# Moving the splitting and parking of the output-projection weights into the retention and value-projection phases, with related scheduling pins and a new matmul order in the attention value product

A Trainium2 kernel in Tile, reviewed for correctness before it was run.

## The reference

~~~python
import math
import jax, jax.numpy as jnp
from jax import lax
import numpy as np
D_MODEL = 1024
BATCH = 1
SEQ = 1024
DEPTH = 1
FOX_HEAD_DIM = 64
FOX_HEADS = (D_MODEL // 2) // FOX_HEAD_DIM
FOX_WIDTH = FOX_HEADS * FOX_HEAD_DIM
RET_HEAD_DIM = 128
RET_HEADS = (D_MODEL - FOX_WIDTH) // RET_HEAD_DIM
RET_WIDTH = RET_HEADS * RET_HEAD_DIM
MIX_WIDTH = FOX_WIDTH + RET_WIDTH
D_FF = 256 * int(math.ceil(8 * D_MODEL / 3 / 256))
CONV_WIDTH = 3
Q_BLOCK = 128
RET_CHUNK = 128
ROPE_BASE = 10000.0
LN_EPS = 1e-5
GN_EPS = 1e-6
ALPHA = (2 * DEPTH) ** 0.25
BETA = (8 * DEPTH) ** -0.25
IN_SIZES = [FOX_WIDTH, FOX_WIDTH, FOX_WIDTH, FOX_HEADS,
            RET_WIDTH, RET_WIDTH, RET_WIDTH, RET_WIDTH]
IN_COLS = sum(IN_SIZES)
IN_SPLITS = [int(v) for v in np.cumsum(IN_SIZES)[:-1]]
kernel_name = "fox_retnet_hymba_deepnorm_adaln_layer"
def layer_norm(x, g, b):
    xf = x.astype(jnp.float32)
    mu = jnp.mean(xf, axis=-1, keepdims=True)
    var = jnp.mean(jnp.square(xf - mu), axis=-1, keepdims=True)
    y = (xf - mu) * lax.rsqrt(var + LN_EPS)
    return (y * g + b).astype(x.dtype)
def forgetting_attention(q, k, v, log_f):
    B, S, H, Dh = q.shape
    nb = S // Q_BLOCK
    scale = Dh ** -0.5
    cum = jnp.cumsum(log_f.astype(jnp.float32), axis=1).transpose(0, 2, 1)
    kh = k.transpose(0, 2, 1, 3)
    vh = v.transpose(0, 2, 1, 3)
    qb = q.reshape(B, nb, Q_BLOCK, H, Dh).transpose(1, 0, 3, 2, 4)
    cb = cum.reshape(B, H, nb, Q_BLOCK).transpose(2, 0, 1, 3)
    key_pos = jnp.arange(S)
    def block(args):
        qi, ci, start = args
        s = jnp.einsum('bhqd,bhkd->bhqk', qi, kh,
                       preferred_element_type=jnp.float32) * scale
        s = s + ci[..., None] - cum[:, :, None, :]
        q_pos = start + jnp.arange(Q_BLOCK)
        s = jnp.where(key_pos[None, :] <= q_pos[:, None], s, -jnp.inf)
        p = jax.nn.softmax(s, axis=-1)
        return jnp.einsum('bhqk,bhkd->bhqd', p.astype(vh.dtype), vh)
    out = lax.map(block, (qb, cb, jnp.arange(nb) * Q_BLOCK))
    return out.transpose(1, 0, 3, 2, 4).reshape(B, S, H * Dh)
def rotate_half(x):
    x1, x2 = jnp.split(x, 2, axis=-1)
    return jnp.concatenate([-x2, x1], axis=-1)
def retention(q, k, v, g):
    B, S, H, dk = q.shape
    dv = v.shape[-1]
    C = RET_CHUNK
    nc = S // C
    dt = q.dtype
    pos = jnp.arange(S, dtype=jnp.float32)
    inv_freq = ROPE_BASE ** (-jnp.arange(0, dk, 2, dtype=jnp.float32) / dk)
    ang = pos[:, None] * inv_freq[None, :]
    ang = jnp.concatenate([ang, ang], axis=-1)
    cos = jnp.cos(ang)[None, :, None, :].astype(dt)
    sin = jnp.sin(ang)[None, :, None, :].astype(dt)
    q = q * cos + rotate_half(q) * sin
    k = (k * cos + rotate_half(k) * sin) * (dk ** -0.5)
    log_gamma = jnp.log1p(-jnp.exp2(-5.0 - jnp.arange(H, dtype=jnp.float32)))
    idx = jnp.arange(C, dtype=jnp.float32)
    diff = idx[:, None] - idx[None, :]
    inner = jnp.where(diff[None] >= 0,
                      jnp.exp(jnp.maximum(diff, 0.0)[None] * log_gamma[:, None, None]),
                      0.0).astype(dt)
    xi = jnp.exp((idx[None, :] + 1.0) * log_gamma[:, None]).astype(dt)
    zeta = jnp.exp((C - 1.0 - idx[None, :]) * log_gamma[:, None]).astype(dt)
    g_chunk = jnp.exp(C * log_gamma).astype(dt)
    def to_chunks(t):
        return t.reshape(B, nc, C, H, t.shape[-1]).transpose(1, 0, 3, 2, 4)
    qc, kc, vc = to_chunks(q), to_chunks(k), to_chunks(v)
    def step(R, xs):
        qi, ki, vi = xs
        s = jnp.einsum('bhnd,bhmd->bhnm', qi, ki) * inner[None]
        o = (jnp.einsum('bhnm,bhmv->bhnv', s, vi)
             + jnp.einsum('bhnd,bhdv->bhnv', qi, R) * xi[None, :, :, None])
        R = (R * g_chunk[None, :, None, None]
             + jnp.einsum('bhmd,bhmv->bhdv', ki * zeta[None, :, :, None], vi))
        return R, o
    R0 = jnp.zeros((B, H, dk, dv), dt)
    _, o = lax.scan(step, R0, (qc, kc, vc))
    o = o.transpose(1, 0, 3, 2, 4).reshape(B, S, H, dv)
    of = o.astype(jnp.float32)
    mu = jnp.mean(of, axis=-1, keepdims=True)
    var = jnp.mean(jnp.square(of - mu), axis=-1, keepdims=True)
    o = ((of - mu) * lax.rsqrt(var + GN_EPS)).astype(dt).reshape(B, S, H * dv)
    return jax.nn.silu(g) * o
def causal_depthwise_conv(u, w, b):
    S = u.shape[1]
    up = jnp.pad(u, ((0, 0), (CONV_WIDTH - 1, 0), (0, 0)))
    y = b
    for i in range(CONV_WIDTH):
        y = y + up[:, i:i + S, :] * w[i]
    return y
def setup_inputs(seed: int = 0) -> dict:
    key = jax.random.key(seed)
    ks = jax.random.split(key, 16)
    f32 = jnp.float32
    x = jax.random.normal(ks[0], (BATCH, SEQ, D_MODEL), f32)
    c = jax.random.normal(ks[1], (BATCH, D_MODEL), f32)
    w_ada = jax.random.normal(ks[2], (DEPTH, D_MODEL, 6 * D_MODEL), f32) * D_MODEL ** -0.5
    b_ada = 0.01 * jax.random.normal(ks[3], (DEPTH, 6 * D_MODEL), f32)
    col_scale = np.ones((IN_COLS,), np.float32)
    fv0 = 2 * FOX_WIDTH
    col_scale[fv0:fv0 + FOX_WIDTH] = BETA
    rv0 = 3 * FOX_WIDTH + FOX_HEADS + 2 * RET_WIDTH
    col_scale[rv0:rv0 + RET_WIDTH] = BETA
    w_in = (jax.random.normal(ks[4], (DEPTH, D_MODEL, IN_COLS), f32)
            * D_MODEL ** -0.5 * jnp.asarray(col_scale))
    b_f = 2.0 + 0.1 * jax.random.normal(ks[5], (DEPTH, FOX_HEADS), f32)
    w_out = jax.random.normal(ks[6], (DEPTH, MIX_WIDTH, D_MODEL), f32) * MIX_WIDTH ** -0.5 * BETA
    ln1_g = 1.0 + 0.02 * jax.random.normal(ks[7], (DEPTH, D_MODEL), f32)
    ln1_b = 0.02 * jax.random.normal(ks[8], (DEPTH, D_MODEL), f32)
    w_up = jax.random.normal(ks[9], (DEPTH, D_MODEL, 2 * D_FF), f32) * D_MODEL ** -0.5 * BETA
    conv_w = jax.random.normal(ks[10], (DEPTH, CONV_WIDTH, 2 * D_FF), f32) * CONV_WIDTH ** -0.5
    conv_b = 0.02 * jax.random.normal(ks[11], (DEPTH, 2 * D_FF), f32)
    w_down = jax.random.normal(ks[12], (DEPTH, D_FF, D_MODEL), f32) * D_FF ** -0.5 * BETA
    ln2_g = 1.0 + 0.02 * jax.random.normal(ks[13], (DEPTH, D_MODEL), f32)
    ln2_b = 0.02 * jax.random.normal(ks[14], (DEPTH, D_MODEL), f32)
    return {"x": x, "c": c, "w_ada": w_ada, "b_ada": b_ada, "w_in": w_in,
            "b_f": b_f, "w_out": w_out, "ln1_g": ln1_g, "ln1_b": ln1_b,
            "w_up": w_up, "conv_w": conv_w, "conv_b": conv_b, "w_down": w_down,
            "ln2_g": ln2_g, "ln2_b": ln2_b}
def reference(x, c, w_ada, b_ada, w_in, b_f, w_out, ln1_g, ln1_b,
              w_up, conv_w, conv_b, w_down, ln2_g, ln2_b):
    B, S, D = x.shape
    for l in range(DEPTH):
        mod = jax.nn.silu(c) @ w_ada[l] + b_ada[l]
        sh1, sc1, g1, sh2, sc2, g2 = jnp.split(mod[:, None, :], 6, axis=-1)
        h = x * (1.0 + sc1) + sh1
        proj = h @ w_in[l]
        fq, fk, fv, ff, rq, rk, rv, rg = jnp.split(proj, IN_SPLITS, axis=-1)
        log_f = jax.nn.log_sigmoid(ff + b_f[l])
        fox = forgetting_attention(
            fq.reshape(B, S, FOX_HEADS, FOX_HEAD_DIM),
            fk.reshape(B, S, FOX_HEADS, FOX_HEAD_DIM),
            fv.reshape(B, S, FOX_HEADS, FOX_HEAD_DIM), log_f)
        ret = retention(
            rq.reshape(B, S, RET_HEADS, RET_HEAD_DIM),
            rk.reshape(B, S, RET_HEADS, RET_HEAD_DIM),
            rv.reshape(B, S, RET_HEADS, RET_HEAD_DIM), rg)
        mix = jnp.concatenate([fox, ret], axis=-1) @ w_out[l]
        x = layer_norm(ALPHA * x + g1 * mix, ln1_g[l], ln1_b[l])
        h = x * (1.0 + sc2) + sh2
        u = causal_depthwise_conv(h @ w_up[l], conv_w[l], conv_b[l])
        a, bv = jnp.split(u, 2, axis=-1)
        y = (jax.nn.gelu(a, approximate=False) * bv) @ w_down[l]
        x = layer_norm(ALPHA * x + g2 * y, ln2_g[l], ln2_b[l])
    return x
_drawn_inputs = setup_inputs
def setup_inputs(seed=0):
    import zlib
    import numpy as np
    out = dict(_drawn_inputs(seed))
    spreads = {}
    factors = {'b_ada': 8.0,
     'b_f': 64.0,
     'ln1_g': 7.872,
     'ln1_b': 8.283,
     'conv_b': 8.0,
     'ln2_g': 7.517,
     'ln2_b': 7.871}
    for name, (base, spread) in spreads.items():
        noise = np.random.default_rng([zlib.crc32(name.encode()), seed]).standard_normal(out[name].shape)
        drawn = base * np.exp(spread * noise) if base else spread * noise
        out[name] = __import__('jax').numpy.asarray(drawn.astype(out[name].dtype))
    for name, factor in factors.items():
        out[name] = (out[name] * factor).astype(out[name].dtype)
    return out
~~~

## The kernel before

This version passed the check below.

Parts that the change does not touch are left out, as marked.

~~~python
from contextlib import ExitStack
import concourse.bass as bass
import concourse.tile as tile
from concourse import mybir
from concourse.masks import make_identity
from concourse._compat import with_exitstack
F32 = mybir.dt.float32
F32R = mybir.dt.float32r
BF16 = mybir.dt.bfloat16
I32 = mybir.dt.int32
AF = mybir.ActivationFunctionType
ALU = mybir.AluOpType
P = 128
S = 1024
D = 1024
NT = S // P
ND = D // P
FH = 8
RH = 4
DFF = 2816
NFF = DFF // P
ALPHA = 2.0 ** 0.25
LN_EPS = 1e-5
GN_EPS = 1e-6
BIG = 1e30
# ... lines 26 to 48 left out
):
    nc = tc.nc
    PS = bass.MemoryType.PSUM
    gp = ctx.enter_context(tc.tile_pool(name="gp", bufs=1))
    cp = ctx.enter_context(tc.tile_pool(name="cp", bufs=1))
    sp = ctx.enter_context(tc.tile_pool(name="sp", bufs=1))
    dp = ctx.enter_context(tc.tile_pool(name="dp", bufs=1, space=bass.MemoryType.DRAM))
    NB = {"H": 16, "VM": 10, "R": 4, "X": 16, "S": 3, "T": 4}
    def slot(tag, shape, dtype, name, padded=None):
        return gp.tile(shape, dtype, tag=tag, bufs=NB[tag], name=name, padded_shape=padded)
    def tmp(shape, dtype, name):
        return sp.tile(shape, dtype, tag="T", bufs=4, name=name, padded_shape=[P, 512])
    def small(shape, name):
        return sp.tile(shape, F32, tag="s", bufs=24, name=name)
# ... lines 63 to 66 left out
    ident = cp.tile([P, P], F32, tag="ident", name="ident")
    make_identity(nc, ident)
    epsc = cp.tile([P, 1], F32, tag="epsc", name="epsc")
    nc.vector.memset(epsc, LN_EPS)
    ones = cp.tile([P, P], F32, tag="ones", name="ones")
    nc.vector.memset(ones, 1.0)
    tri = cp.tile([P, P], F32, tag="tri", name="tri")
# ... lines 74 to 78 left out
    cb = cp.tile([P, 7, ND], F32, tag="cb", name="cb")
    nc.sync.dma_start(cb, cb_cols)
    bcol = cb[:, 1:7, :]
    cs = cp.tile([P, ND], F32, tag="cs", name="cs")
# ... lines 83 to 87 left out
    mod2 = cp.tile([P, 2, ND], F32, tag="mod2", name="mod2")
# ... lines 89 to 106 left out
    ps = ctx.enter_context(tc.tile_pool(name="ps", bufs=1, space=PS))
    def bank2(name):
        return ps.tile([P, 1024], F32, tag="A", bufs=2, name=name)
    def bank(name):
        return ps.tile([P, 512], F32, tag="B", bufs=4, name=name)
# ... lines 112 to 114 left out
    def queued(key, fn, *args, **kw):
        if key in order:
            with tc.issue_after(order[key].ins):
                order[key] = fn(*args, **kw)
        else:
            order[key] = fn(*args, **kw)
    gates = dp.tile([2, D], F32, tag="gates", name="gates")
    gcol = cp.tile([P, 2, ND], F32, tag="gcol", name="gcol")
# ... lines 123 to 132 left out
    def ret_w(h, j, raw):
        tag = "X" if h % 2 == 0 else "VM"
        w = slot(tag, [P, 2, 512], F32R, f"wr{h}_{j}")
        nc.scalar.copy(w[:, 0, :], raw)
        nc.gpsimd.tensor_tensor(out=w[:, 1, :], in0=raw, in1=f(w[:, 0, :]), op=ALU.subtract)
        return w
    def ret_load(h, j, ws):
# ... lines 140 to 143 left out
    def three(pt, ahi, alo, whi, wlo, start, stop, mm=nc.tensor.matmul):
        mm(pt, ahi, whi, start=start, stop=False)
        mm(pt, ahi, wlo, start=False, stop=False)
        mm(pt, alo, whi, start=False, stop=stop)
    def in_turn(*args, **kw):
        queued("PE", nc.tensor.matmul, *args, **kw)
    def vec(fn, **kw):
        return queued("DVE", fn, **kw)
    def vec_scalar(**kw):
        vec(nc.vector.tensor_scalar, **kw)
    def vec_tensor(**kw):
        vec(nc.vector.tensor_tensor, **kw)
    def turn(*args):
        queued("PE", nc.tensor.transpose, *args)
    blk = tc.block(name='r', schedule_with_timeline_sim=True)
    blk.__enter__()
    csp = [bank2(f"csp{q}")[:, :512] for q in range(2)]
    fa = [bank2(f"fa{i}") for i in range(2)]
    first = [fa[0][:, :512], fa[0][:, 512:], fa[1][:, :512], fa[1][:, 512:]]
    first += [bank(f"fb{i}") for i in range(3)]
    w0 = []
    mod1 = cp.tile([P, ND, 2], F32, tag="mod1", name="mod1")
    hs = {}
    def ret_consts():
        tr = slot("S", [P, 2, NT, 64], F32, "trig")
        queued("SP", nc.sync.dma_start, tr, trig)
        rc = cp.tile([P, 3, RH], F32, tag="rc", name="rc")
        queued("SP", nc.sync.dma_start, rc, rcols)
        w1_load(2)
        dec = slot("S", [P, RH, P], F32, "dec")
        queued("SP", nc.sync.dma_start, dec, decay)
        w1_load(3)
        bfb = cp.tile([P, FH], F32, tag="bfb", name="bfb")
        queued("SP", nc.sync.dma_start, bfb, bcast_rows(b_f, FH))
        lnc = cp.tile([P, 2, ND], F32, tag="lnc", name="lnc")
        queued("SP", nc.sync.dma_start, lnc, ln1_cols)
        cw = cp.tile([P, 2 * NFF, 4], F32, tag="cw", name="cw")
        return tr, dec, rc, bfb, lnc, cw
    def h_cuts(j):
        return [slice(0, 512), slice(512, S)] if j < 2 else [slice(0, S)]
    def h_load(j):
        if j >= ND:
            return
        a = [slot("VM", [P, D], F32, f"ada1_{j}_{k}") for k in range(2)]
        for k in range(2):
            queued("SP", nc.sync.dma_start, a[k], ada1[j, k])
        raw = slot("R", [P, 512], F32, f"wrr0_{j}")
        queued("SP", nc.sync.dma_start, raw, w_ret[0, :, j, :])
        xt = slot("VM" if j % 2 else "S", [P, S], F32, f"xt{j}")
        for sl in h_cuts(j):
            queued("SP", nc.sync.dma_start, xt[:, sl], xT[j * P:(j + 1) * P, sl])
        hs[j] = (a, raw, xt)
    def h_cast(j):
        w = slot("X", [P, 2, 512], F32R, f"wr0_{j}")
        queued("ACT", nc.scalar.copy, w[:, 0, :], hs[j][1])
        w0.append(w)
    def h_sum(j, i):
        a, out, first = hs[j][0][i], mod1[:, j, i:i + 1], bcol[:, i, j:j + 1]
        queued("DVE", nc.vector.tensor_tensor_reduce, **row_sum(a, slice(0, D), out, first))
# ... lines 203 to 208 left out
    def cond_copy(pcs, q):
        dst = csb[:, 512 * q:512 * q + 512]
        if q == 0:
            queued("ACT", nc.scalar.copy, dst, pcs[q])
        else:
            queued("DVE", nc.vector.tensor_copy, dst, pcs[q])
    def h_low(j):
        raw, w = hs[j][1], w0[j]
        queued("DVE", nc.vector.tensor_tensor,
               out=w[:, 1, :], in0=raw, in1=f(w[:, 0, :]), op=ALU.subtract)
    def h_mod(j):
        xt = hs[j][2]
# ... lines 221 to 233 left out
    def h_lo(j, part=0):
# ... lines 235 to 237 left out
        queued("DVE", nc.vector.tensor_tensor, out=hlo[j][:, sl], in0=hs[j][2][:, sl],
               in1=f(hhi[j][:, sl]), op=ALU.subtract)
    def keep_on(n):
        for _ in range(n):
# ... lines 242 to 316 left out
    mixR = dp.tile([RH, P, S], F32, tag="mixR", name="mixR")
# ... lines 318 to 353 left out
    def ret_a(h, c, st):
# ... lines 355 to 361 left out
        if c < NT - 1:
            kz = sp.tile([P, P], F32, tag="kz", bufs=2, name=f"kz{h}_{c}")
            nc.scalar.activation(kz, row[:, P:2 * P], AF.Copy, scale=rc[:, 0, h:h + 1])
            st["kz"] = kz
    def ret_b(h, c, st):
# ... lines 367 to 372 left out
        sT = sp.tile([P, P], F32, tag="sT", bufs=3, name=f"sT{h}_{c}")
        vec(nc.vector.tensor_tensor, out=sT, in0=pS[:, 0:128], in1=dec[:, h, :], op=ALU.mult)
        st["sT", c] = sT
        if c < NT - 1:
            R = sp.tile([P, P], F32, tag="Rs", bufs=3, name=f"R{h}_{c}")
            if c == 0:
                vec(nc.vector.tensor_copy, out=R, in_=pS[:, 128:256])
            else:
                vec(nc.vector.scalar_tensor_tensor, out=R, in0=st["R"][-1], scalar=rc[:, 1, h:h + 1], in1=pS[:, 128:256],
                    op0=ALU.mult, op1=ALU.add,
                )
            st["R"].append(R)
    def ret_c(h, c, st):
# ... lines 386 to 393 left out
        bs = small([P, 6], f"bs{h}_{c}")
        vec(nc.vector.bn_stats, out=bs, in_=po[:, 0:128])
        nc.scalar.copy(q, po[:, 0:128])
        vec(nc.vector.bn_aggr, out=st["mv"][:, c, :], in_=bs)
    def ret_swish(h, c, st):
        row = st["st"][c // 2][:, c % 2, :]
        k, g = row[:, P:2 * P], row[:, 3 * P:4 * P]
        nc.scalar.activation(k, g, AF.Tanh, scale=0.5)
        vec(nc.vector.scalar_tensor_tensor, out=g, in0=k, scalar=1.0, in1=g, op0=ALU.add, op1=ALU.mult
        )
    def ret_norm(h, part, st):
        if part == 0:
            t, r = small([P, NT], f"gt{h}"), small([P, NT], f"gr{h}")
            vec(nc.vector.tensor_scalar, out=t, in0=st["mv"][:, :, 1], scalar1=rc[:, 2, h:h + 1],
                scalar2=None, op0=ALU.mult)
            vec(nc.vector.tensor_scalar, out=t, in0=t, scalar1=rc[:, 2, h:h + 1], scalar2=GN_EPS,
                op0=ALU.mult, op1=ALU.add)
            st["root"] = [r, t, small([P, NT], f"wg{h}")]
# ... lines 412 to 415 left out
        for _ in range(2):
            root_step(r, t, w, NT, vec_scalar, vec_tensor)
        vec(nc.vector.tensor_scalar, out=r, in0=r, scalar1=rc[:, 2, h:h + 1], scalar2=0.5,
            op0=ALU.mult, op1=ALU.mult)
        mr = small([P, NT], f"mr{h}")
        vec(nc.vector.scalar_tensor_tensor, out=mr, in0=st["mv"][:, :, 0], scalar=-1.0, in1=r,
            op0=ALU.mult, op1=ALU.mult)
        st["r"], st["mr"] = r, mr
    def ret_gate(h, c, st):
        row = st["st"][c // 2][:, c % 2, :]
        o, g = row[:, 0:P], row[:, 3 * P:4 * P]
        with tc.issue_after(turned["last"].ins):
            nc.scalar.activation(o, o, AF.Identity, scale=st["r"][:, c:c + 1],
                                 bias=st["mr"][:, c:c + 1])
        nc.gpsimd.tensor_tensor(out=o, in0=o, in1=g, op=ALU.mult)
    def ret_out(h, half, st):
        pt = bank(f"py{h}_{half}")
        for i in range(4):
            c = half * 4 + i
            turn(
                pt[:, i * P:(i + 1) * P], st["st"][c // 2][:, c % 2, 0:P], ident
            )
        for q in range(2):
            yt = tmp([P, 256], F32, f"yt{h}_{half}_{q}")
            nc.scalar.copy(yt, pt[:, q * 256:(q + 1) * 256])
            s0 = half * 512 + q * 256
            nc.sync.dma_start(mixR[h, :, s0:s0 + 256], yt)
    wv = []
    def v_load(j):
        for i in range(2):
            raw = slot("R", [P, 520], F32, f"wvr{j + i}")
            nc.sync.dma_start(raw, w_v[:, j + i, :])
            w = slot("X", [P, 2, 520], F32R, f"wv{j + i}", [P, 2, 576])
            nc.scalar.copy(w[:, 0, :], raw)
            eng = nc.vector if j == ND - 2 else nc.gpsimd
            eng.tensor_tensor(
                out=w[:, 1, :], in0=raw, in1=f(w[:, 0, :]), op=ALU.subtract
            )
            wv.append(w)
    sts = []
    def ret_state(h):
        st = [slot("X", [P, 2, 512], F32, f"rst{h}_{i}") for i in range(4)]
        sts.append({
            "st": st,
            "mv": sp.tile([P, NT, 2], F32, tag="mv", bufs=2, name=f"mv{h}"),
            "R": [],
# ... lines 462 to 465 left out
    def at(t, fn, h, c):
        todo.setdefault(t, []).append((fn, h, c))
    for n in range(RH * NT):
        h, c = divmod(n, NT)
        ta = max(2 * n + A0, 2 * NT - 1 + (5 * n + 3) // 4)
        tb = ta + 1
        t_c = tb + 2
# ... lines 473 to 476 left out
        at(t_c + 1, ret_swish, h, c)
    for h in range(RH):
        t = max(2 * NT * (h + 1) + N0, ends[h] + 1)
        for q in range(2):
            at(t + q, ret_norm, h, q)
# ... lines 482 to 485 left out
    RANK = (ret_c, ret_b, ret_a, ret_swish, ret_gate, ret_norm, ret_out)
    def emit(t):
        for fn, h, c in sorted(todo.pop(t, []), key=lambda e: RANK.index(e[0])):
            fn(h, c, sts[h])
    def mod_load(n):
        m, j = divmod(n, ND)
        if m < 4:
            mst["next"] = slot("R", [P, D], F32, f"ada2_{m}_{j}")
            nc.sync.dma_start(mst["next"], ada2[m, j])
    def mod_rows(m):
        pt = bank(f"gT{m}")
        turn(pt[:ND, :P], gcol[:, m, :], ident)
        row = tmp([ND, P], F32, f"grow{m}")
        nc.scalar.copy(row, pt[:ND, :P])
        nc.sync.dma_start(gates[m:m + 1, :].rearrange("o (j p) -> (o j) p", p=P), row)
    def mod_piece():
        n = mst.get("n", 0)
        m, j = divmod(n, ND)
        if m < 4:
            a = mst["next"]
            mod_load(n + 1)
            mod_part(m, j, a)
            mst["n"] = n + 1
    ret_state(0)
    for c in range(7):
        ret_rows(0, c, first[c], sts[0])
        if c < 3:
            ret_spin(c, sts[0])
    w1_cast(3)
    for k in (6, 7):
        w1_low(k)
    ws, nws = w0, [w for w, _ in w1]
    for m in range(NT - 1, RH * NT):
        h, c = divmod(m, NT)
        if c == 0:
            ret_state(h)
            ws, nws = nws, []
        pt = ret_proj(h, c, ws, 0, None)
        emit(2 * m)
        if m < NT:
            ret_spin(3, sts[0])
            ret_spin(4, sts[0])
        ret_proj(h, c, ws, 1, pt)
        ret_rows(h, c, pt, sts[h])
        emit(2 * m + 1)
        if m < NT:
            ret_spin(5, sts[0])
            ret_spin(6, sts[0])
        ret_spin(c, sts[h])
        if m >= NT + 2:
            mod_piece()
        if m > 2 * NT and c == 1:
            mod_piece()
        if m == NT + 1:
            mod_load(0)
        if 0 < h < RH - 1 and 3 <= c < 7:
            ret_load(h + 1, 2 * (c - 3), nws)
        if h == RH - 1 and 2 <= c < 6:
            v_load(2 * (c - 2))
    wraw, pins, ones_ = {}, {}, {}
    NC = 64 + 3
    def fox_consts():
        late = ones_["late"] = slot("X", [P, S], F32, "late")
        nc.gpsimd.memset(late, 0.0)
        nc.gpsimd.affine_select(
            out=late[:, S - P:], in_=late[:, S - P:], pattern=[[-1, P]], compare_op=ALU.is_ge,
            fill=BIG, base=0, channel_multiplier=1,
        )
        for p in range(2):
            q1 = ones_[p] = slot("X", [P, S], F32R, f"q1_{p}")
            nc.gpsimd.memset(f(q1[64:NC, :]), 1.0)
    def fox_alloc(h):
        t = {"qq": slot("X", [P, S], F32R, f"qq{h}"), "kk": slot("X", [P, S], F32R, f"kk{h}"),
             "kc": slot("X" if h < 2 else "VM", [P, S], F32R, f"kc{h}"), "q1": ones_[h % 2]}
        nc.gpsimd.dma_start(
# ... lines 561 to 565 left out
    def fox_w(h, half):
        sl = slice(4 * half, 4 * half + 4)
        raw, (whi, wlo) = wraw[h], wqk
        nc.scalar.copy(whi[:, sl, :], raw[:, sl, :])
        nc.vector.tensor_tensor(
            out=wlo[:, sl, :], in0=raw[:, sl, :], in1=f(whi[:, sl, :]), op=ALU.subtract
        )
    L = cp.tile([P, NT, FH], F32, tag="L", name="L")
    V2 = [slot("VM", [P, NT, P], F32R, f"V2_{h}") for h in range(FH)]
    cum_d = dp.tile([3, 64, P], F32, tag="cum_d", name="cum_d")
    def v_proj(c, n):
# ... lines 577 to 586 left out
        for i in range(4):
            h = 4 * n + i
            a, b = (0, 64) if h % 2 == 0 else (64, 0)
            nc.scalar.copy(V2[h][:, c, a:a + 64], pt[:, i * 64:(i + 1) * 64])
            nc.vector.tensor_tensor(
                out=V2[h][:, c, b:b + 64], in0=pt[:, i * 64:(i + 1) * 64],
                in1=f(V2[h][:, c, a:a + 64]), op=ALU.subtract,
            )
    def lt(name):
        return sp.tile([P, NT, FH], F32, tag="lt", bufs=4, name=name)
    def log_forget():
# ... lines 598 to 616 left out
        )
        nc.vector.tensor_scalar(out=L, in0=L, scalar1=0.0, scalar2=None, op0=ALU.min)
        nc.vector.tensor_tensor(out=L, in0=L, in1=e, op=ALU.subtract)
        Lp = lt("lp")
        nc.vector.memset(Lp[:, 0, :], 0.0)
# ... lines 622 to 626 left out
    def cum_forget(Lp):
# ... lines 628 to 632 left out
        cum = lt("cum")
        cumr = cum.rearrange("p c h -> p (c h)").rearrange("p (h c) -> p h c", h=FH)
        nc.vector.tensor_copy(cumr, pc[:, :64].rearrange("p (c h) -> p h c", h=FH))
        return cum
    def cum_store(cum):
        pc = bank("pcumT")
        turn(pc[:64, :P], cum.rearrange("p c h -> p (c h)"), ident)
        parts = tmp([64, 3 * P], F32R, "cumT").rearrange("h (u q) -> h u q", u=3)
        rest = tmp([64, P], F32, "cumr")
        nc.vector.tensor_copy(parts[:, 0, :], pc[:64, :P])
        nc.vector.tensor_tensor(out=rest, in0=pc[:64, :P], in1=f(parts[:, 0, :]),
                                op=ALU.subtract)
        nc.vector.tensor_copy(parts[:, 1, :], rest)
        nc.vector.tensor_tensor(out=parts[:, 2, :], in0=rest, in1=f(parts[:, 1, :]),
                                op=ALU.subtract)
        nc.sync.dma_start(cum_d.rearrange("u h q -> h u q"), f(parts))
    for q in range(2 * NT):
        n, c = 1 - q // NT, q % NT
        v_proj(c, n)
        emit(2 * RH * NT + q)
        if q < 8:
            mod_piece()
        if q in (2, 10):
            mod_rows(q // 8)
        if q == 3:
            wqk = [slot("X", [P, ND, P], F32R, f"wq{n}") for n in "hl"]
            fox_load(0)
            for half in range(2):
                fox_w(0, half)
        if q == 8:
            Lp = log_forget()
        if q == 12:
            cum = cum_forget(Lp)
        if q == 13:
            cum_store(cum)
        if q == 14:
            fox_load(1)
            fox_consts()
        if q == 15:
            T = {0: fox_alloc(0)}
    blk.__exit__(None, None, None)
    mixF = {}
    def fox_proj(h, T, t, part):
        whi, wlo = wqk
# ... lines 677 to 687 left out
        if part == 3:
            nc.scalar.activation(qq[:64, sl], pt[:64], AF.Copy, scale=-0.125)
            nc.scalar.copy(kk[:64, sl], pt[64:])
            nc.vector.scalar_tensor_tensor(
                out=qq[64:, sl], in0=pt[:64], scalar=-0.125, in1=f(qq[:64, sl]),
                op0=ALU.mult, op1=ALU.subtract,
            )
            pins["evac"] = nc.vector.tensor_tensor(
                out=kc[:64, sl], in0=pt[64:], in1=f(kk[:64, sl]), op=ALU.subtract
            )
            nc.scalar.copy(q1[:64, sl], f(qq[:64, sl]))
            nc.vector.tensor_copy(kk[64:, sl], f(kk[:64, sl]))
    def fox_scores(h, i, T, beside=None):
        qq, q1, kk, kc = T["qq"], T["q1"], T["kk"], T["kc"]
        span = (i + 1) * P
        tag = "S" if i % 2 == 0 else "R" if h < FH - 1 else "VM"
        Ssb = slot(tag, [P, S], F32, f"S{h}_{i}")
        cuts = [(0, min(max(span, 256), 512))]
        off = 0
        if span > 512:
# ... lines 708 to 713 left out
        for k0, k1 in cuts:
            nc.tensor.matmul(pt[:, k0:k1], qq[:, qs], kk[:, k0:k1], start=True, stop=False)
            nc.tensor.matmul(pt[:, k0:k1], q1[:NC, qs], kc[:NC, k0:k1], start=False, stop=True)
        with tc.issue_after(pins["evac"].ins):
            pins["min"] = nc.vector.tensor_tensor_reduce(
                out=Ssb[:, :span], in0=pt[:, :span], in1=ones_["late"][:, S - span:], scale=1.0,
                scalar=3e38, op0=ALU.add, op1=ALU.min, accum_out=mn,
            )
        if beside is not None:
# ... lines 723 to 733 left out
    PT = {}
    SPANS = ((0, 2), (3, 5), (6, 7))
    GROUP = [g for g, (a, b) in enumerate(SPANS) for _ in range(a, b + 1)]
    LAID = (((0, 1, 2),), ((4, 0, 1), (5, 2, 3)), ((0, 1, 2, 3), (4, 5, 6, 7)))
    def where(g, kb, i):
        i0, i1 = SPANS[g]
        for t, part in enumerate(LAID[g]):
            if kb in part:
                at_ = 0
                for o in part[:part.index(kb)]:
                    at_ += (i1 + 1 - min(max(o, i0), i1 - 1)) * P
                return t, at_ + (i - min(max(kb, i0), i1 - 1)) * P
    def blocks(tile_, at_, step, n):
        if n == 1:
            return tile_[:, at_:at_ + P].unsqueeze(1)
        lead = at_ % step
        k = at_ // step
        if lead + P <= step and (k + n) * step <= S:
            return tile_.rearrange("p (k q) -> p k q", q=step)[:, k:k + n, lead:lead + P] \
                if S % step == 0 else \
                tile_[:, k * step:(k + n) * step].rearrange("p (k q) -> p k q", q=step)[:, :, lead:lead + P]
        base = tile_[:, at_:at_ + P]
        return bass.AP(tensor=base.tensor, offset=base.offset, ap=[base.ap[0], [step, n], [1, P]])
    def fox_turn(h, i, Ssb):
        g = GROUP[i]
        a, b = SPANS[g]
        parts = LAID[g]
        if i == a:
            PT[h, g] = [[slot("X", [P, S], F32R, f"pt{h}_{g}_{t}_{u}") for u in range(2)]
                        for t in range(len(parts))]
            t, at_ = where(g, b, b - 1)
            for u in range(2):
                nc.vector.memset(f(PT[h, g][t][u][:, at_:at_ + P]), 0.0)
        used = 4
        for t, part in enumerate(parts):
            kbs = [kb for kb in part if kb <= i]
            n = len(kbs)
            if n == 0:
                continue
            if used + n > 4:
                pt_, used = bank(f"pt{h}_{i}_{t}"), 0
            pt = pt_[:, used * P:]
            used += n
            for q, kb in enumerate(kbs):
                nc.tensor.transpose(
                    pt[:, q * P:(q + 1) * P], Ssb[:, kb * P:(kb + 1) * P], ident
                )
            src = pt[:, :n * P].rearrange("p (k q) -> p k q", q=P)
            at_ = [where(g, kb, i)[1] for kb in kbs]
            step = at_[1] - at_[0] if n > 1 else P
            assert at_ == [at_[0] + step * q for q in range(n)]
            dh, dl = [blocks(PT[h, g][t][u], at_[0], step, n) for u in range(2)]
            nc.scalar.copy(dh, src)
            nc.vector.tensor_tensor(out=dl, in0=src, in1=f(dh), op=ALU.subtract)
    def fox_pv(h, g):
        odd = h % 2
        i0, i1 = SPANS[g]
        pts = PT.pop((h, g))
        pv = bank(f"pv{h}_{g}")
        for kb in range(i1 + 1):
            q0 = min(max(kb, i0), i1 - 1)
            t, at_ = where(g, kb, q0)
            for u in range(2):
                nc.tensor.matmul(
                    pv[:, (q0 - i0) * P:(i1 + 1 - i0) * P], V2[h][:, kb, :],
                    pts[t][u][:, at_:at_ + (i1 + 1 - q0) * P],
                    start=(kb == 0 and u == 0), stop=(kb == i1 and u == 1),
                    skip_group_check=True,
                )
        a, b = (0, 64) if not odd else (64, 0)
        sums = []
        for j0, j1 in ((i0, min(i1, NT // 2 - 1)), (max(i0, NT // 2), i1)):
            if j0 > j1:
                continue
            q0 = j0 % 4 * P
            dst = mixF[h // 4, j0 // 4][a:a + 64, (h // 2) % 2, q0:q0 + (j1 + 1 - j0) * P]
            src = pv[:, (j0 - i0) * P:(j1 + 1 - i0) * P]
            nc.scalar.copy(dst, src[b:b + 64])
            sums.append(dict(out=dst, in0=src[a:a + 64], in1=dst, op=ALU.add))
        return sums
    AB = cp.tile([P, 2, ND], F32, tag="AB", name="AB")
    nc.vector.tensor_tensor(out=AB, in0=lnc, in1=mod2[:, 0:1, :].to_broadcast([P, 2, ND]),
                            op=ALU.mult)
    nc.vector.tensor_tensor(out=AB[:, 1, :], in0=AB[:, 1, :], in1=mod2[:, 1, :], op=ALU.add)
    accs = []
    hr, hop = {}, {}
    x1d = dp.tile([NT, P, D], F32, tag="x1d", name="x1d")
# ... lines 821 to 823 left out
    def cols_hi(key, c, src, sl):
        nc.scalar.copy(hop[key][0][c][:, :, sl], src[:, :, sl])
    def cols_lo(key, c, src, sl):
        hi, lo = hop[key][0][c][:, :, sl], hop[key][1][c][:, :, sl]
        return nc.vector.tensor_tensor(out=lo, in0=src[:, :, sl], in1=f(hi),
                   op=ALU.subtract)
    def op_split_cols(key, c, src, sl):
        cols_hi(key, c, src, sl)
# ... lines 832 to 846 left out
    def h2_out(i, q, pt):
        n, q0 = i % 2, (i // 2) * P
        for b in range(4):
            j = 4 * q + b
            nc.scalar.activation(
                hr[j // 2, n][:, j % 2, q0:q0 + P], pt[:, b * P:(b + 1) * P], AF.Identity,
                scale=AB[:, 0, j:j + 1], bias=AB[:, 1, j:j + 1],
            )
    def h2_turn(i):
        h2_tiles(i)
        for q in range(2):
            h2_out(i, q, h2_pe(i, q))
            if i % 2 == 0:
                q0 = (i // 2) * P
                for c in range(2):
                    op_split_cols("21" if q else "11", c, hr[2 * q + c, 0],
                                  slice(q0, q0 + P))
    def h2_low(i):
        if i == 3:
            op_tiles("22", "VM")
            h2_sums(slice(0, 2 * P))
        elif i > 3 and i % 2:
            h2_sums(slice(i // 2 * P, i // 2 * P + P))
    def h2_part(c, sl):
        return [hr[j, n][:, :, sl] for j in (c, 2 + c) for n in range(2)]
    def h2_sum1(c, sl):
        e1, o1, e2, o2 = h2_part(c, sl)
        nc.vector.tensor_tensor(out=e1, in0=e1, in1=o1, op=ALU.subtract)
    def h2_sum3(c, sl):
        e1, o1, e2, o2 = h2_part(c, sl)
        nc.vector.scalar_tensor_tensor(out=o1, in0=o1, scalar=-1.0, in1=o2, op0=ALU.mult, op1=ALU.add)
    def h2_sum2(c, sl):
        e1, o1, e2, o2 = h2_part(c, sl)
        nc.vector.scalar_tensor_tensor(out=o2, in0=e1, scalar=-1.0, in1=o2, op0=ALU.mult, op1=ALU.subtract)
    def h2_sum4(c, sl):
        e1, o1, e2, o2 = h2_part(c, sl)
        nc.vector.scalar_tensor_tensor(out=e2, in0=o2, scalar=-1.0, in1=e2, op0=ALU.mult, op1=ALU.subtract)
    def h2_sums(sl):
        for c in range(2):
            op_split_cols("22", c, hr[2 + c, 1], sl)
            for step in (h2_sum1, h2_sum3, h2_sum2, h2_sum4):
                step(c, sl)
    TOPS = {"t1": (0, 0), "t2": (2, 1), "t3": (0, 1), "t4": (2, 0)}
    def top_hi(key, c, sl):
        jp, n = TOPS[key]
        if key not in hop:
            op_tiles(key, "H")
        cols_hi(key, c, hr[jp + c, n], sl)
    def top_lo(key, c, sl):
        jp, n = TOPS[key]
        return cols_lo(key, c, hr[jp + c, n], sl)
    def h2_split(key, sl):
        for c in range(2):
            top_hi(key, c, sl)
            low = top_lo(key, c, sl)
        return low
    wod = [dp.tile([2, P, D], F32, tag=f"wod{m}", name=f"wod{m}") for m in range(ND)]
    PIECES = [(m, slice(n, n + 512)) for m in (4, 5, 6, 7, 0, 1, 2, 3) for n in (0, 512)]
    park, wo = {}, {}
    def park_load(k):
        if k < len(PIECES):
            m, sl = PIECES[k]
            park[k] = [tmp([P, 512], F32, f"park{k}_{u}") for u in range(2)]
            pins["load"] = nc.sync.dma_start(park[k][1], w_out[m * P:(m + 1) * P, sl])
    def park_high(k):
        hi, raw = park[k]
        nc.scalar.copy(hi.bitcast(F32R), raw)
    def park_low(k):
        if k in park:
            hi, raw = park[k]
            with tc.issue_after(pins["min"].ins):
                nc.vector.tensor_tensor(out=raw.bitcast(F32R), in0=raw, in1=hi, op=ALU.subtract)
    def park_store(k):
        if k in park:
            m, sl = PIECES[k]
            for u, t in enumerate(park.pop(k)):
                nc.sync.dma_start(wod[m][u][:, sl], t)
    def wo_load(m):
        wo[m] = []
        for u in range(2):
            t = slot("H", [P, D], F32, f"wo{u}_{m}")
            nc.sync.dma_start(t, wod[m][u])
            wo[m].append(t.bitcast(F32R))
    sos, rows_, mxs, ops = {}, {}, {}, {}
    def x_load(i):
# ... lines 932 to 934 left out
    def op_load(i):
# ... lines 936 to 940 left out
        nc.sync.dma_start(
            so[:, 0:512].rearrange("p (h s) -> p h s", h=RH),
            mixR[:, :, i * P:(i + 1) * P].rearrange("h d s -> d h s"),
        )
    def op_split(i, m4):
        half, q0 = i // 4, (i % 4) * P
        s_ = slot("R", [P, 2, 4, P], F32R, f"mxs{i}_{m4}")
        for k in range(2):
            if m4 == 0:
                src = mixF[k, half][:, :, q0:q0 + P]
            else:
                src = rows_[i][:, 256 * k:256 * k + 256].rearrange("p (h s) -> p h s", h=2)
            nc.scalar.copy(s_[:, 0, 2 * k:2 * k + 2, :], src)
            nc.vector.tensor_tensor(
                out=s_[:, 1, 2 * k:2 * k + 2, :], in0=src,
                in1=f(s_[:, 0, 2 * k:2 * k + 2, :]), op=ALU.subtract,
            )
        mxs[i, m4] = s_
    def op_half(i, m4, n, mid=None):
        if m4 == 1:
            if i in (0, NT - 1):
                ops.setdefault(i, []).append(bank(f"op{i}_{n}"))
            elif n == 0:
                pt = bank2(f"op{i}")
                ops[i] = [pt[:, :512], pt[:, 512:]]
        s_ = mxs[i, m4]
        sl = slice(n * 512, (n + 1) * 512)
        for m in range(4 * m4, 4 * m4 + 4):
            if mid is not None and m == 4 * m4 + 2:
                mid()
            three(ops[i][n], s_[:, 0, m % 4, :], s_[:, 1, m % 4, :],
                  wo[m][0][:, sl], wo[m][1][:, sl], m == 4, m == 3)
    def op_mm(i, m4):
        for n in range(2):
# ... lines 975 to 994 left out
        nc.vector.reciprocal(r, r)
        pins["bias"] = nc.vector.tensor_tensor(out=nmu, in0=nmu, in1=r, op=ALU.mult)
        pins["norm"] = nc.scalar.activation(acc, acc, AF.Identity, scale=r, bias=nmu)
        nc.sync.dma_start(x1d[i], acc)
    def op_end(i):
        for n in range(2):
            op_sum(i, n)
        op_mean(i)
        op_norm(i)
    NK = NFF // 2
    sd = dp.tile([4, NK, P, 512], F32, tag="sd", name="sd")
    td = dp.tile([4, NK, P, 512], F32, tag="td", name="td")
    wdq = w_down.rearrange("(k t p) d -> t k p d", t=2, p=P)
    def add_to(dst, src):
        return nc.gpsimd.dma_start(dst, src, accum_op=ALU.add, max_dma_last_dim=2048)
    def down_base(m):
        for q, k in [divmod(v, NK) for v in range(m, 4 * NK, FH)]:
            t, n = ((0, 0), (1, 1), (1, 1), (1, 0))[q]
            with tc.issue_after(pins["load"].ins):
                nc.sync.dma_start(td[q, k], wdq[t, k][:, n * 512:(n + 1) * 512])
    LAG = 3
    LOWS = [NT * h + i for h in range(FH - 1) for i in ((0, 3, 5) if h in (3, 5) else (3, 5))]
    LOWS = {v: k for k, v in enumerate(LOWS)}
    LOADS = {0: (4, 5), 1: (6, 7), 2: (0, 1), 3: (2, 3)}
    for part in range(4):
        fox_proj(0, T[0], 0, part)
    for part in range(2):
        fox_proj(0, T[0], 1, part)
    Sb = {}
    def proj(h, i):
        if i < 3:
            if (h, i) != (0, 0):
                fox_proj(h, T[h], 1, i + 1)
        elif h + 1 < FH:
            fox_proj(h + 1, T[h + 1], *divmod(i - 3, 4))
    for s_ in range(FH * NT + LAG + 1):
        h, i = divmod(s_, NT)
        if h < FH:
            if i == 0:
                if h % 4 == 0:
                    for half in range(2):
                        mixF[h // 4, half] = slot("VM", [P, 2, 512], F32, f"mixF{h // 4}_{half}")
            if i == 3:
                if h + 1 < FH:
                    T[h + 1] = fox_alloc(h + 1)
            if 3 <= i < NT - 1:
                proj(h, i)
            k = LOWS.get(s_)
            Sb[s_] = fox_scores(h, i, T[h], None if k is None else lambda: park_low(k))
            if i == NT - 1:
                proj(h, i)
            if i == 4 and h + 2 < FH:
                fox_load(h + 2)
            if i == 6:
                down_base(h)
            if k is not None:
                park_store(k)
            for v, k in LOWS.items():
                if s_ == max(v - 4, 0):
                    park_load(k)
                if s_ == v - 2:
                    with tc.issue_after(pins["exp"].ins):
                        park_high(k)
        r = s_ - LAG - 1
# ... lines 1059 to 1061 left out
        r = s_ - LAG
        if 0 <= r < FH * NT:
            fox_turn(r // NT, r % NT, Sb.pop(r))
        for kw in sums:
            nc.vector.tensor_tensor(**kw)
        if h < FH and i < 3:
            proj(h, i)
        if i in (1, 2) and h + 1 < FH:
            fox_w(h + 1, i - 1)
        if h == FH - 1 and i == 0:
            for q in range(2):
                op_load(q)
            g_row = slot("S", [P, D], F32, "g_row0")
            nc.sync.dma_start(g_row, bcast_rows(gates[0], D))
        if h == FH - 1:
            for m in LOADS.get(i, ()):
                wo_load(m)
            if i in (2, 3):
                op_split(i - 2, 1)
            if i >= NT - 2:
                op_half(0, 1, i - NT + 2)
        if s_ == FH * NT:
            for q in range(2):
                x_load(q)
# ... lines 1086 to 1092 left out
    gd = dp.tile([NFF, P, S], F32, tag="gd", name="gd")
# ... lines 1094 to 1139 left out
    OPB = {1: "11", 2: "21", 3: "22", 4: "t4", 5: "t1", 6: "t2", 7: "t3"}
# ... lines 1141 to 1303 left out
    LATE = [(4, k) for k in range(NK - 3, NK)]
# ... lines 1305 to 1471 left out
    PORD = (1, 2, 6, 5, 3, 7, 4)
    prep = [(p, k) for p in PORD for k in range(NK)]
    AHEAD = 11
# ... lines 1475 to 1493 left out
    SIDE = {
# ... lines 1495 to 1507 left out
    X_ = [bank(f"dX{i}") for i in range(4)]
    for pi, p in enumerate(PORD[:-1]):
        on_x = p in (1, 6, 7)
        if p in (2, 5):
            Z_ = banks4(f"dZ{p}_")
# ... lines 1513 to 1584 left out
def kernel(**inputs):
# ... lines 1586 to 1619 left out
    for name, v in arrs.items():
        v = np.ascontiguousarray(v)
        arrays[f"in_{name}_dram"] = v
        args.append(nc.dram_tensor(f"in_{name}_dram", v.shape, mybir.dt.from_np(v.dtype), kind="ExternalInput").ap())
    args.append(nc.dram_tensor("out_0_dram", (S, D), F32, kind="ExternalOutput").ap())
# ... lines 1625 to 1629 left out
~~~

## The change

The output-projection weights are split into a rounded high part and a low remainder and parked in DRAM as `wod`, to be reloaded by `wo_load` in the last attention head. This version moves most of that work out of the attention loop into the retention loop and the value projection. It uses one persistent `S` slot and a three-step rotation of load, split and store, and leaves the last pieces to head `FH - 2`. It also pins some ScalarE copies behind `turned["last"]`, and groups the value-product matmuls by high and low part.

~~~diff
--- before.py
+++ after.py
@@ -161,8 +161,11 @@
     fa = [bank2(f"fa{i}") for i in range(2)]
     first = [fa[0][:, :512], fa[0][:, 512:], fa[1][:, :512], fa[1][:, 512:]]
     first += [bank(f"fb{i}") for i in range(3)]
     w0 = []
+    wod = [dp.tile([2, P, D], F32, tag=f"wod{m}", name=f"wod{m}") for m in range(ND)]
+    PIECES = [(m, slice(n, n + 512)) for m in (4, 5, 6, 7, 0, 1, 2, 3) for n in (0, 512)]
+    park = {}
     mod1 = cp.tile([P, ND, 2], F32, tag="mod1", name="mod1")
     hs = {}
     def ret_consts():
         tr = slot("S", [P, 2, NT, 64], F32, "trig")
@@ -177,8 +180,9 @@
         queued("SP", nc.sync.dma_start, bfb, bcast_rows(b_f, FH))
         lnc = cp.tile([P, 2, ND], F32, tag="lnc", name="lnc")
         queued("SP", nc.sync.dma_start, lnc, ln1_cols)
         cw = cp.tile([P, 2 * NFF, 4], F32, tag="cw", name="cw")
+        park["ret"] = slot("S", [P, 2, 512], F32, "park")
         return tr, dec, rc, bfb, lnc, cw
     def h_cuts(j):
         return [slice(0, 512), slice(512, S)] if j < 2 else [slice(0, S)]
     def h_load(j):
@@ -436,9 +440,10 @@
                 pt[:, i * P:(i + 1) * P], st["st"][c // 2][:, c % 2, 0:P], ident
             )
         for q in range(2):
             yt = tmp([P, 256], F32, f"yt{h}_{half}_{q}")
-            nc.scalar.copy(yt, pt[:, q * 256:(q + 1) * 256])
+            with tc.issue_after(turned["last"].ins):
+                nc.scalar.copy(yt, pt[:, q * 256:(q + 1) * 256])
             s0 = half * 512 + q * 256
             nc.sync.dma_start(mixR[h, :, s0:s0 + 256], yt)
     wv = []
     def v_load(j):
@@ -505,8 +510,26 @@
             a = mst["next"]
             mod_load(n + 1)
             mod_part(m, j, a)
             mst["n"] = n + 1
+    def early_park(k, step):
+        m, sl = PIECES[k]
+        t = park["ret"]
+        if step == 0:
+            nc.sync.dma_start(t[:, 1, :], w_out[m * P:(m + 1) * P, sl])
+        elif step == 1:
+            with tc.issue_after(turned["last"].ins):
+                nc.scalar.copy(t[:, 0, :].bitcast(F32R), t[:, 1, :])
+            vec(nc.vector.tensor_tensor, out=t[:, 1, :].bitcast(F32R), in0=t[:, 1, :],
+                in1=t[:, 0, :], op=ALU.subtract)
+        else:
+            for u in range(2):
+                nc.sync.dma_start(wod[m][u][:, sl], t[:, u, :])
+    def early_parks(n):
+        k, step = divmod(n, 3)
+        if k < EARLY:
+            early_park(k, step)
+    EARLY = 14
     ret_state(0)
     for c in range(7):
         ret_rows(0, c, first[c], sts[0])
         if c < 3:
@@ -535,8 +558,10 @@
         if m >= NT + 2:
             mod_piece()
         if m > 2 * NT and c == 1:
             mod_piece()
+        if m > NT:
+            early_parks(m - NT - 1)
         if m == NT + 1:
             mod_load(0)
         if 0 < h < RH - 1 and 3 <= c < 7:
             ret_load(h + 1, 2 * (c - 3), nws)
@@ -651,8 +676,9 @@
         v_proj(c, n)
         emit(2 * RH * NT + q)
         if q < 8:
             mod_piece()
+        early_parks((RH - 1) * NT - 1 + q)
         if q in (2, 10):
             mod_rows(q // 8)
         if q == 3:
             wqk = [slot("X", [P, ND, P], F32R, f"wq{n}") for n in "hl"]
@@ -789,12 +815,12 @@
         odd = h % 2
         i0, i1 = SPANS[g]
         pts = PT.pop((h, g))
         pv = bank(f"pv{h}_{g}")
-        for kb in range(i1 + 1):
-            q0 = min(max(kb, i0), i1 - 1)
-            t, at_ = where(g, kb, q0)
-            for u in range(2):
+        for u in range(2):
+            for kb in range(i1 + 1):
+                q0 = min(max(kb, i0), i1 - 1)
+                t, at_ = where(g, kb, q0)
                 nc.tensor.matmul(
                     pv[:, (q0 - i0) * P:(i1 + 1 - i0) * P], V2[h][:, kb, :],
                     pts[t][u][:, at_:at_ + (i1 + 1 - q0) * P],
                     start=(kb == 0 and u == 0), stop=(kb == i1 and u == 1),
@@ -899,11 +925,9 @@
         for c in range(2):
             top_hi(key, c, sl)
             low = top_lo(key, c, sl)
         return low
-    wod = [dp.tile([2, P, D], F32, tag=f"wod{m}", name=f"wod{m}") for m in range(ND)]
-    PIECES = [(m, slice(n, n + 512)) for m in (4, 5, 6, 7, 0, 1, 2, 3) for n in (0, 512)]
-    park, wo = {}, {}
+    wo = {}
     def park_load(k):
         if k < len(PIECES):
             m, sl = PIECES[k]
             park[k] = [tmp([P, 512], F32, f"park{k}_{u}") for u in range(2)]
@@ -1012,10 +1036,9 @@
             t, n = ((0, 0), (1, 1), (1, 1), (1, 0))[q]
             with tc.issue_after(pins["load"].ins):
                 nc.sync.dma_start(td[q, k], wdq[t, k][:, n * 512:(n + 1) * 512])
     LAG = 3
-    LOWS = [NT * h + i for h in range(FH - 1) for i in ((0, 3, 5) if h in (3, 5) else (3, 5))]
-    LOWS = {v: k for k, v in enumerate(LOWS)}
+    LOWS = {NT * (FH - 2) + 3 + 2 * n: EARLY + n for n in range(len(PIECES) - EARLY)}
     LOADS = {0: (4, 5), 1: (6, 7), 2: (0, 1), 3: (2, 3)}
     for part in range(4):
         fox_proj(0, T[0], 0, part)
     for part in range(2):
~~~

## The check

The check is the build for the chip, then a run in the instruction-level simulator with its race detector on. The run must end, and the outputs must be finite and agree with the reference within bounds. The ways it can end:

A. it passes
B. a data race: two accesses to the same memory (SBUF, PSUM or DRAM) that nothing orders, a PSUM bank conflict among them
C. a semaphore race: a wait that different increments can meet, or an increment or clear that is not ordered with a wait and can change what the wait sees
D. deadlock or hang: instructions wait on each other for ever, whether the build finds the cycle, the simulator stops, or the run times out
E. NaN or inf turns up in an output or on the way
F. wrong values: finite, but they differ from the reference by more than the check allows
G. a read of memory that was never written or still holds another tile's data, or an access out of bounds
H. the build refuses the kernel: no space, an operand or instruction that the hardware rules do not allow, or a check of the builder such as low-precision accumulation
I. the chip stops the program with an error

## The review, before the run

**Coverage of `wod` (least trusted).** `PIECES` has 16 entries, and every one must be stored before `wo_load(m)` reads the whole of `wod[m][u]`. Each early piece takes three calls: `k, step = divmod(n, 3)`.

- In the retention loop, `if m > NT: early_parks(m - NT - 1)` runs for m = 9..31, so n = 0..22.
- In the value projection, `early_parks((RH - 1) * NT - 1 + q)` runs for q = 0..15, so n = 23..38.
- Together n = 0..38, which is 39 calls or 13 complete pieces, k = 0..12. The last call is `divmod(38, 3) = (12, 2)`, the store of piece 12.

The constant is `EARLY = 14`. Piece 13 would need n = 39, 40 and 41, which no loop produces. The late path does not take it either. `LOWS = {NT * (FH - 2) + 3 + 2 * n: EARLY + n ...}` gives {51: 14, 53: 15}, so `park_load` sees only pieces 14 and 15.

`PIECES[13]` is `(2, slice(512, 1024))`. Columns 512 to 1023 of both planes of `wod[2]` are therefore never written. At h = 7, i = 2 or 3, `LOADS` reaches m = 2 (i = 3, s_ = 59), and `nc.sync.dma_start(t, wod[m][u])` reads all 1024 columns. Tile can order that read after piece 12's stores, but no write exists for the other half.

The simulator holds NaN there. The values would go into `wo[2]` and through `three(...)` into the n = 1 half of every output-projection tile, then through the layer norm into everything. Nothing downstream masks them. `EARLY = 13` would have matched the 39 calls.

**`pins["load"]`.** `down_base(h)` uses `tc.issue_after(pins["load"].ins)` from s_ = 6. The only setter in view is `park_load`, which now first runs at s_ = 47; `early_park` does not set the key. Unless an omitted function such as `fox_load` also sets it, tracing stops with a KeyError. This is the main rival outcome.

**The `S` slots.** `NB["S"]` is 3. `trig`, `dec` and the park tile fill them through the retention phase. The early `xt` tiles are written before the park tile's first DMA at m = 9. Attention score tiles come only after the last park store at q = 15. Safe from the lines shown, unless omitted code uses a fourth.

**The single park tile.** Step 0 loads plane 1. Step 1 writes plane 0 from it, then subtracts in place on plane 1. Step 2 stores both planes. Tile tracks the read before the next piece's overwrite. The in-place subtract has identical input and output addresses. Both planes are written through F32R views, as the old path did.

**Added pins.** `turned["last"]` is already used by `ret_gate`. The first early use is at m = 10. `ret_a` pieces start around t = 15 (m = 7), so it is probably set by then. The edges run from earlier to later traced instructions, so they form no cycle among themselves.

**`fox_pv` order.** The first matmul is still kb = 0, u = 0 with `start`. There q0 = i0, so it covers all columns of the group. The Trainium skill's page "PSUM — Partial Sum Buffer" says the starting matmul clears the written bits over the bank and later ones accumulate. The last is still kb = i1, u = 1 with `stop`. Only fp32 summation order changes, which is negligible.

**Late pieces.** Pieces 14 and 15 load at s_ = 47 and 49, split by 51 and 53, and are stored then, well before `wo_load(3)` at s_ = 59. Safe.

**Semaphores and races.** Tile generates all waits. The DRAM tiles `wod` are tracked, and moving their allocation earlier changes no dependency.

The certain fault is the read of the unwritten half of `wod[2]`. Whether it is reported as that read or as the NaN it brings is the remaining doubt.

A 2%, B 2%, C 1%, D 4%, E 31%, F 3%, G 38%, H 18%, I 1%

Forecast: G

## The result

The version produced NaN or inf.

~~~text
NonfiniteError: wod2_105 has 65536 nan elements, 50%
~~~

## The repair

A later version passed the same check. Against the failing version:

~~~diff
--- before.py
+++ after.py
@@ -522,19 +522,19 @@
             vec(nc.vector.tensor_tensor, out=t[:, 1, :].bitcast(F32R), in0=t[:, 1, :],
                 in1=t[:, 0, :], op=ALU.subtract)
         else:
             for u in range(2):
                 nc.sync.dma_start(wod[m][u][:, sl], t[:, u, :])
     def early_parks(n):
         k, step = divmod(n, 3)
         if k < EARLY:
             early_park(k, step)
-    EARLY = 14
+    EARLY = 13
     ret_state(0)
     for c in range(7):
         ret_rows(0, c, first[c], sts[0])
         if c < 3:
             ret_spin(c, sts[0])
     w1_cast(3)
     for k in (6, 7):
         w1_low(k)
     ws, nws = w0, [w for w, _ in w1]
@@ -1031,19 +1031,19 @@
     wdq = w_down.rearrange("(k t p) d -> t k p d", t=2, p=P)
     def add_to(dst, src):
         return nc.gpsimd.dma_start(dst, src, accum_op=ALU.add, max_dma_last_dim=2048)
     def down_base(m):
         for q, k in [divmod(v, NK) for v in range(m, 4 * NK, FH)]:
             t, n = ((0, 0), (1, 1), (1, 1), (1, 0))[q]
             with tc.issue_after(pins["load"].ins):
                 nc.sync.dma_start(td[q, k], wdq[t, k][:, n * 512:(n + 1) * 512])
     LAG = 3
-    LOWS = {NT * (FH - 2) + 3 + 2 * n: EARLY + n for n in range(len(PIECES) - EARLY)}
+    LOWS = {v: EARLY + n for n, v in enumerate((NT * 5 + 5, NT * 6 + 3, NT * 6 + 5))}
     LOADS = {0: (4, 5), 1: (6, 7), 2: (0, 1), 3: (2, 3)}
     for part in range(4):
         fox_proj(0, T[0], 0, part)
     for part in range(2):
         fox_proj(0, T[0], 1, part)
     Sb = {}
     def proj(h, i):
         if i < 3:
             if (h, i) != (0, 0):
~~~

## Which parts matter

Each of these was run through the same check:

- only the part of the repair at lines 531 to 531 (from `EARLY = 14`) of the failing version: passed the check

## Why

**The fault.** `PIECES` lists 16 half-rows of `w_out`, and before the change `LOWS` held 16 entries, one for each piece. The change divides the pieces between an early path and a late path. Both are bounded by one constant, `EARLY = 14`, but the early path has too few calls to finish 14 pieces.

`k, step = divmod(n, 3)` gives each piece three calls: load, split, store.

- The retention loop calls `early_parks(m - NT - 1)` for m = 9 to 31, so n = 0 to 22.
- The value projection calls `early_parks((RH - 1) * NT - 1 + q)` for q = 0 to 15, so n = 23 to 38.

That is 39 calls, which finish pieces 0 to 12. The last is `divmod(38, 3)` = (12, 2), the store of piece 12. Piece 13 needs n = 39, 40 and 41, and no shown loop produces them.

The guard `if k < EARLY:` only limits k from above; it does not make the calls happen. The late path starts at `EARLY + n`, so `LOWS` is {51: 14, 53: 15}. Piece 13 is skipped by both paths.

**How the message follows.** `PIECES[13]` is `(2, slice(512, 1024))`. In head 7, trip i = 3, `LOADS` gives (2, 3), and `wo_load(2)` issues `nc.sync.dma_start(t, wod[m][u])` over all 1024 columns. One plane `wod[2][u]` has 128 × 1024 = 131072 elements. The missing half is 128 × 512 = 65536 elements, or 50%. The message says exactly this: `wod2_105 has 65536 nan elements, 50%`. The whole tile has 262144 elements, so the figure fits one plane, as a single load reads it.

**The repair.** `EARLY = 13` makes both paths meet. The early path finishes pieces 0 to 12, and the late range gives three entries for 13, 14 and 15. This line alone, with the `LOWS` expression unchanged, passed the check. In that run `LOWS` is {51: 13, 53: 14, 55: 15}, and the last store at s_ = 55 comes before the load of `wod[3]` at s_ = 59. It is a cure: the missing half is now loaded, split and stored.

The rewritten `LOWS` line puts the three late pieces at 45, 51 and 53. It changes when they are done and is not needed for a pass.

That line alone, with `EARLY = 14`, was not run. By the code it would map to 14, 15 and 16. Piece 13 would still be missing, and `park_high(16)` would read `park[16]`, which `park_load` never creates.

The added `tc.issue_after(turned["last"].ins)` pins, the `fox_pv` matmul order, the park tile in the `S` slots and the earlier allocation of `wod` have no part in the fault. They are all present in the passing run.

**Not settled.** The message does not name the instruction or say which of the two planes was reported. Both lack the same half.

## On a chip

Yes: the code would load whatever bytes lie in that half of `wod[2]` and use them as weights for columns 512 to 1023 of every output-projection tile, so the result would very likely be wrong. This rests on the code; nothing shown says what those DRAM bytes would hold, so NaN is the simulator's form of it, and no run on a chip is shown.

## The review in hindsight

The review named the cause exactly but chose another letter. It counted 39 calls, named piece 13 and `PIECES[13]` as `(2, slice(512, 1024))`, named the load at s_ = 59, and said that `EARLY = 13` would match. The deciding step was to set the range of n from both loops against three calls per piece, instead of trusting the constant.

The letter went wrong at "Whether it is reported as that read or as the NaN it brings is the remaining doubt". The review had already written "The simulator holds NaN there". Each `wod{m}` is a DRAM tile in `dp`, and no earlier tile owned those bytes, so a refusal over a stale owner could not apply. Never-written DRAM filled with NaN and read as float32, as here, then shows itself as a nonfinite value in the load's source. Those facts, with `wod` a DRAM tile read as float32, were all available before the run and favoured E.

The path through `three(...)` and the layer norm was not needed: the message already names `wod2`.

The `pins["load"]` doubt is closed by the runs. Tracing got past `down_base`, so a line left out above must set that key.

## What to carry to other kernels

When work is cut into pieces and spread over the trips of other loops, count the calls those loops make and compare them with pieces times steps per piece. A guard such as `if k < EARLY` bounds the work from above and does not show that it is finished. When one constant divides the work between two paths, check that the first path reaches it and that the second starts there, since a later load needs every part it reads to have been written before it.
